# A change to a kernel

A Trainium2 kernel in raw Bass. Each change is traced through the code before it is run; then its result is given, and at the end why.

## The inputs

From the reference program:

~~~python
D_MODEL = 1024
BATCH = 1
SEQ = 512
DEPTH = 1
D_CONV = D_MODEL
CONV_A_WIDTH = 3
EXPAND = 2
D_INNER = EXPAND * D_MODEL
HEAD_DIM = 64
N_HEADS = D_INNER // HEAD_DIM
N_GROUPS = 4
D_STATE = 128
SSD_CONV_WIDTH = 4
CHUNK = 128
D_XBC = D_INNER + 2 * N_GROUPS * D_STATE
D_FF = 2816
FFN_CONV_WIDTH = 3
N_IN = 2 * D_MODEL + 3 * D_CONV + D_INNER + D_XBC + N_HEADS
EPS = 1e-5
DT_MIN = 1e-3
DT_MAX = 1e-1
HGRN_KDIM = 128
HGRN_VDIM = 128
HGRN_HEADS = D_MODEL // HGRN_KDIM
HGRN_WIDTH = HGRN_HEADS * HGRN_KDIM
GLA_CHUNK = 64
SG_CHUNK = 128
SG_GROUP_CH = 128
SG_GROUPS = D_MODEL // SG_GROUP_CH
SG_WIDTH = SG_GROUPS * SG_GROUP_CH
IN_SPLITS = (HGRN_WIDTH, HGRN_WIDTH, HGRN_WIDTH, HGRN_WIDTH, HGRN_WIDTH,
             SG_WIDTH, SG_WIDTH, SG_WIDTH, D_MODEL, D_MODEL)
IN_WIDTH = 5 * HGRN_WIDTH + 3 * SG_WIDTH + 2 * D_MODEL
RMS_EPS = 1e-6
LN_EPS = 1e-5
LB_FLOOR = 1e-20
_drawn_inputs = setup_inputs
def setup_inputs(seed=0):
    out = dict(first_inputs(seed))
    for name, value in second_inputs(seed + 1).items():
        if name != "x":
            out[name + "_2"] = value
    return out
def setup_inputs(seed=0):
    import zlib
    import numpy as np
    out = dict(_drawn_inputs(seed))
    spreads = {}
    factors = {'ssd_conv_b': 3.712,
     'd_skip': 7.921,
     'ssd_norm_w': 5.303,
     'norm_ffn_w': 3.828,
     'ffn_conv_b': 5.904,
     'gnorm_w_2': 4.373,
     'ln_w_2': 6.084,
     'ln_b_2': 30.778,
     'b_s_2': 2.825}
    for name, (base, spread) in spreads.items():
        noise = np.random.default_rng([zlib.crc32(name.encode()), seed]).standard_normal(out[name].shape)
        drawn = base * np.exp(spread * noise) if base else spread * noise
        out[name] = __import__('jax').numpy.asarray(drawn.astype(out[name].dtype))
    for name, factor in factors.items():
        out[name] = (out[name] * factor).astype(out[name].dtype)
    return out
~~~

## The kernel

This version passes the check below. Parts that the changes do not touch are left out, as marked.

~~~python
from contextlib import ExitStack
import numpy as np
import concourse.bass as bass
from concourse import mybir
P = 128
T = 512
D = 1024
KT = D // P
D_INNER = 2 * D
HEADS = 32
HEAD_DIM = 64
GROUPS = 4
D_STATE = 128
D_XBC = D_INNER + 2 * GROUPS * D_STATE
D_FF = 2816
FT = D_FF // P
# ... lines 17 to 21 left out
RAW_RING = 4
HI_RING = 3
AHEAD = 2
ACCS = 3
LEVELS = (64, 32, 16, 8, 4)
# ... lines 27 to 33 left out
GATE_A, GATE_S, B_A, C_A, V_A, Z, XBC = np.cumsum([0, D, D, D, D, D, D_INNER]).tolist()
# ... lines 35 to 75 left out
PROLOGUE = ([("v", j) for j in range(KT)] + [("f", 0), ("b", 0), ("q", 0), ("i", 0), ("u", 0), ("u", 1)])
# ... lines 77 to 87 left out
VISIT = [
# ... lines 89 to 113 left out
NLEV = len(LEVEL_STEP)
# ... lines 115 to 130 left out
def fourth_uses():
    out = []
    for h in range(KT):
        if h:
            out += [("stat", h - 1)]
        out += [("mix", j) for j in MIXES[h][:1]] + [("state", h, 0)]
        out += [("state", h, 1)] + [("mix", j) for j in MIXES[h][1:]]
# ... lines 138 to 143 stand in the diff
        keys += head_blocks(h)
    keys += [("pa", j) for j in range(KT)] + [("out", j) for j in range(KT)]
    return keys
# ... lines 147 to 156 left out
def build(nc, x_in, wall, par_in, consts_in, masks_in, ws_in, bs_in, spill, running, out):
    ctx = ExitStack()
    with ctx:
        base = [-(-nc.sbuf_base // 64) * 64]
        def place(name, shape, dtype, at):
            return nc.alloc_sbuf_tensor_at(name, shape, dtype, offset=at)
        def fixed(name, shape, dtype):
            size = int(np.prod(shape[1:])) * (1 if dtype == U8 else 4)
            at = base[0]
            base[0] += -(-size // 64) * 64
            return place(name, shape, dtype, at)
        def sem(name):
            return ctx.enter_context(nc.semaphore(name))
# ... lines 170 to 174 left out
        X = fixed("X", [P, KT, T], F32)
        act_at = base[0]
        u_high = fixed("u_high", [P, KT, T], F32R)
        u_low = fixed("u_low", [P, KT, T], F32R)
        par = fixed("par", [P, NPAR], F32)
        cst = fixed("cst", [P, 5, P], F32)
        ident, ones, upper = cst[:, 0], cst[:, 1], cst[:, 2]
        identR = fixed("identR", [P, P], F32R)
        masks = fixed("masks", [P, len(LEVELS), T], U8)
        tok_at = base[0]
# ... lines 185 to 189 left out
        eps = fixed("eps", [P, 4], F32)
        w_both = fixed("w_both", [P, KT], F32)
        sums = fixed("sums", [P, T], F32)
        F = base[0]
        K = 1024
        def pcol(name, k=0):
            return par[:, PCOL[name] + k:PCOL[name] + k + 1]
        M = place("M", [P, KT, T], F32, F)
        masks_f = place("masks_f", [P, len(LEVELS), T], F32, F)
# ... lines 199 to 203 left out
        t0 = F + 48 * K
# ... lines 205 to 213 left out
        xdt = place("xdt", [P, NCH, T], F32, t0 + 10 * K)
        xdec = place("xdec", [P, NCH - 1, T], F32, t0 + 18 * K)
        seg = place("seg", [P, 2, T], F32, t0 + 24 * K)
        cexp = place("cexp", [P, 2, T], F32, t0 + 28 * K)
        zs = place("zs", [P, 4, T], F32, t0 + 32 * K)
        gsum = place("gsum", [P, GROUPS, T], F32, t0 + 40 * K)
# ... lines 220 to 225 stand in the diff
        h1_raw = place("h1_raw", [P, T], F32, F + 88 * K)
        h1_conv = place("h1_conv", [P, T], F32, F + 90 * K)
        h3_raw = place("h3_raw", [P, T], F32, F + 92 * K)
        sq = place("sq", [P, 2, T], F32, F + 96 * K)
        sq_b = place("sq_b", [P, 2, T], F32, F + 100 * K)
# ... lines 231 to 237 stand in the diff
            at = zone[0]
            zone[0] += -(-int(np.prod(shape[1:])) * 4 // 32) * 32
            return place(name, shape, dtype, at)
        VG = here("VG", [P, KT, T])
        bh_at = zone[0]
        GB = here("GB", [P, KT, T])
        b_high = place("b_high", [P, KT, T], F32R, bh_at)
        SA = place("SA", [P, KT, T], F32, bh_at)
# ... lines 246 to 251 stand in the diff
        ga_at = zone[0]
        AG = here("AG", [P, 2, 2, 2, T])
        X2 = place("X2", [P, KT, T], F32, ga_at)
        R = here("R", [P, 4, T])
# ... lines 256 to 275 left out
        ps = [ctx.enter_context(nc.psum_tensor(f"bank{k}", [P, T], F32)) for k in range(8)]
        side = ps[ACCS:]
        landed = [sem(f"landed{s}") for s in range(RAW_RING)]
        hi_done, lo_done, block_done = sem("hi_done"), sem("lo_done"), sem("block_done")
        acc_free = [sem(f"acc_free{s}") for s in range(ACCS)]
        s_par, s_cst, s_masks, s_out = sem("s_par"), sem("s_cst"), sem("s_masks"), sem("s_out")
# ... lines 282 to 288 stand in the diff
            sem(f"dt_{k}") for k in "ln acum exp done turned tok".split())
        c_tap, c_silu = sem("conv_tap"), sem("conv_silu")
        s3_done, s3_free, st_done, st_taken, s_scaled = (
            sem(f"ssd_{k}") for k in "third third_free state state_taken scaled".split())
        s_min, s_exp, s_mat, s_y, s_ytaken = (sem(f"ssd_{k}") for k in "min exp mat y ytaken".split())
# ... lines 294 to 300 stand in the diff
        v_sum, v_cent, v_sq, v_added, v_rstd = (sem(f"ln_{k}") for k in "sum cent sq added rstd".split())
        visit = sem("visit")
        mx_scaled, mx_biased, mx_split = sem("mix_scaled"), sem("mix_biased"), sem("mix_split")
        t_done, t_free, f4_done, f4_free = sem("turn_done"), sem("turn_free"), sem("fourth_done"), sem("fourth_free")
        g_soft, g_log, g_low = sem("gate_soft"), sem("gate_log"), sem("gate_low")
        x_diff, x_exp, x_pair, x_mm, x_put = (sem(f"hg_{k}") for k in "diff exp pair mm put".split())
        e_key, e_tot, e_exp, e_mul = (sem(f"edge_{k}") for k in "key tot exp mul".split())
        o_mm, o_sq, o_rstd, o_taken, ya_split, n_split = (
            sem(k) for k in "o_mm o_sq o_rstd o_taken ya_split n_split".split())
# ... lines 310 to 321 left out
        def bank(key):
            return ps[TILE[key] % ACCS]
        def wait_block(eng, key):
            eng.wait_ge(block_done, AT[key] + 1)
        def wait_taken(eng, key):
            eng.wait_ge(acc_free[TILE[key] % ACCS], TILE[key] // ACCS + 1)
        def give(ins, key):
            ins.then_inc(acc_free[TILE[key] % ACCS], 1)
        def third_bank(use):
            return side[3 * (THIRD[use] % 2)]
        def wait_third(eng, use):
            eng.wait_ge(s3_done, THIRD[use] + 1)
            wait_for(eng, s3_free, THIRD[use])
        def wait_for(eng, s, count):
            if count > 0:
# ... lines 337 to 352 stand in the diff
                sp.dma_start(out.rearrange("(k p) t -> p k t", p=P)[:, k:k + 1], X2[:, k:k + 1]).then_inc(s_out, 16)
            sp.wait_ge(s_out, KT * 16)
        @block.tensor
        def _(pe):
            def wblock(key, moving, k0=0, k1=KT, first=0, at=0, start=True, stop=True, ready=None):
                xh, xl = moving
                n = AT[key]
                acc = bank(key)
                if k0 == first:
                    if start:
                        wait_for(pe, acc_free[TILE[key] % ACCS], TILE[key] // ACCS)
                    pe.wait_ge(lo_done, n + 1)
                for k in range(k0, k1):
                    if ready:
                        pe.wait_ge(ready[0], ready[1] + k + 1)
                    for j, (w, x) in enumerate(((w_high[:, n % HI_RING], xh), (w_high[:, n % HI_RING], xl),
                                                (w_low[:, n % RAW_RING], xh))):
                        ins = pe.matmul(acc[:], w[:, k], x[:, at + k],
                                        start=start and k == first and j == 0,
                                        stop=stop and k == KT - 1 and j == 2)
                if k1 == KT:
                    ins.then_inc(block_done, 1)
            def pair_blocks(first, second, moving, ready, base, stop=True, between=None):
                for key in (first, second):
                    wait_for(pe, acc_free[TILE[key] % ACCS], TILE[key] // ACCS)
                    pe.wait_ge(lo_done, AT[key] + 1)
                xh, xl = moving
                for k in range(KT):
                    pe.wait_ge(ready, base + k + 1)
                    for key in (first, second):
                        n = AT[key]
                        for j, (w, x) in enumerate(((w_high[:, n % HI_RING], xh), (w_high[:, n % HI_RING], xl),
                                                    (w_low[:, n % RAW_RING], xh))):
                            ins = pe.matmul(bank(key)[:], w[:, k], x[:, k], start=k == 0 and j == 0,
                                            stop=stop and k == KT - 1 and j == 2)
                        if k == KT - 1:
                            ins.then_inc(block_done, 1)
                    if between and k == KT // 2:
                        between()
            def stat(summed, squared, both=False):
                for part, (total, last) in enumerate(((sums, sq), (sums_b, sq_b))[:2 if both else 1]):
                    if part == 0:
                        pe.wait_ge(n_sum, summed)
                    pe.matmul(side[part][:], ones, total[:], start=True, stop=False)
                for part, (total, last) in enumerate(((sums, sq), (sums_b, sq_b))[:2 if both else 1]):
                    if part == 0:
                        pe.wait_ge(n_sq, squared)
                    pe.matmul(side[part][:], ones, last[:, (KT - 1) % 2], start=False, stop=True).then_inc(n_stat, 1)
            def turn(use, src, chunks):
                wait_for(pe, t_free, TURN[use])
                for n, c in enumerate(chunks):
                    ins = pe.transpose(side[2][:, n * P:(n + 1) * P], src[:, c * P:(c + 1) * P], ident)
                ins.then_inc(t_done, 1)
            def sum_of(use, src):
# ... lines 407 to 427 stand in the diff
            pe.wait_ge(d_done, 1)
            for j in range(3):
                for c in range(NCH):
                    k = j * NCH + c
                    pe.transpose(side[0][:, k * HEADS:(k + 1) * HEADS], dtw[:, j, c * P:(c + 1) * P],
                                 cst[0:HEADS, 0, 0:HEADS])
# ... lines 434 to 441 left out
            def turn_ssd(use, src, silu):
                pe.wait_ge(c_silu, silu + 1)
# ... lines 444 to 463 left out
            def head_y(g, h):
                n, j = 8 * g + h, h // 2
                rows = slice(HEAD_DIM * (h % 2), HEAD_DIM * (h % 2) + HEAD_DIM)
# ... lines 467 to 501 left out
            pair_blocks(("s_out", 0, 0), ("s_out", 1, 0), (y_high, y_low), y_split, 0, stop=False,
                        between=lambda: group_sum(GROUPS - 1))
            for key in S_OUT[2:]:
                half = key[2]
                wblock(key, (y_high, y_low), at=half * KT, start=half == 0, stop=half == 1,
# ... lines 507 to 529 stand in the diff
            def level(h, n):
                at = NLEV * h + n
                pe.wait_ge(x_pair, at + 1)
                wait_for(pe, x_put, at - 1)
# ... lines 534 to 605 left out
            for h in range(KT):
                blocks = head_blocks(h)
                steps = half_steps(h)
                for c, key in enumerate(blocks):
                    moving = (b_high, b_low) if key[0] == "pb" else U
                    if key == ("pb", 0):
                        pe.wait_ge(mx_split, KT)
                    wblock(key, moving)
                    for q in steps[2 * c] + steps[2 * c + 1]:
                        step(h, q)
            for j in range(KT):
# ... lines 617 to 623 stand in the diff
        def _(act):
            link = Chain(act, astep)
            def high(n):
                if n >= NBLK:
                    return
                act.wait_ge(landed[n % RAW_RING], 16 * (n // RAW_RING) + 16)
                wait_for(act, block_done, n - HI_RING + 1)
                act.activation(w_high[:, n % HI_RING], raw[:, n % RAW_RING], ACT.Copy).then_inc(hi_done, 1)
            def ahead(key):
                high(AT[key] + AHEAD)
            def evac(key, out, func=ACT.Copy, rows=P, **kw):
                wait_block(act, key)
                give(act.activation(out, bank(key)[0:rows], func, **kw), key)
            def power(out, src, stat, scale, bias):
# ... lines 638 to 649 stand in the diff
                if second is not None:
# ... lines 651 to 669 stand in the diff
            act.wait_ge(s_par, 16)
            evac(("dt", 0), dtw[:, 3], ACT.Identity, bias=par[0:HEADS, PCOL["dt_bias"]:PCOL["dt_bias"] + 1], rows=HEADS)
# ... lines 672 to 763 left out
            def cast_y(k):
# ... lines 765 to 770 left out
                act.activation(y_high[:, k], Y[:, k], ACT.Copy).then_inc(y_cast, 1)
# ... lines 772 to 774 left out
            for m, key in enumerate(S_OUT):
# ... lines 776 to 782 left out
                if m == 0:
# ... lines 784 to 788 left out
                    evac(("gate_s", KT - 1), sig_s[:, KT - 1], ACT.Sigmoid)
                    table[0] = "sigmoid"
            for j in range(KT):
                ahead(("o", j))
# ... lines 793 to 827 stand in the diff
            act.activation(lbc[:, 1], lbc[:, 1], ACT.Ln).then_inc(lb_a, 1)
            act.activation(lbc[:, 2], lbc[:, 2], ACT.Ln).then_inc(lb_a, 1)
            def gate_abs(h):
# ... lines 831 to 833 left out
                ks = [link.mark(act.activation(g[:, d], R[:, d], ACT.Abs)) for d in range(2)]
# ... lines 835 to 844 left out
            def gate_floor(h):
                g = AG[:, h % 2, :, 1]
                ks = []
# ... lines 848 to 864 left out
            def level_exp(h, n):
                if h >= KT:
                    return
                at = NLEV * h + n
                act.wait_ge(x_diff, at + 1)
                x = XL[:, at % 3]
                act.activation(x[:, 0], x[:, 0], ACT.Exp, scale=1.0 if n == 0 else -1.0)
# ... lines 872 to 879 stand in the diff
                    act.wait_ge(v_cent, k + 1)
                    wait_for(act, v_added, k - 1)
                    act.activation(ln_sq[k % 2], VG[:, k], ACT.Square).then_inc(v_sq, 1)
                if key == ("b", 0):
                    act.wait_ge(t_done, TURN[("mean",)] + 1)
                    act.activation(ln_a[:], side[2][:], ACT.Copy, scale=1.0 / D).then_inc(t_free, 1)
# ... lines 886 to 888 left out
                if key == ("q", 0):
                    ks = gate_abs(0)
# ... lines 891 to 893 left out
                if key == ("i", 0):
                    ks = gate_floor(0)
# ... lines 896 to 908 left out
            def end_of_head(h):
                silu, gelu, sigmoid = VISIT[h]
                direct = head_blocks(h)[7]
                def through(key, func):
                    at = place_of(key)
# ... lines 914 to 1002 left out
            for h in range(KT):
                first = {s[0]: key for key, s in zip(head_blocks(h), block_steps(h))}
# ... lines 1005 to 1020 left out
                        act.activation(SA[:, k], SA[:, k], ACT.Sigmoid).then_inc(visit, 1)
            act.preload_act_table_set(LOG_SET)
# ... lines 1023 to 1031 stand in the diff
            tt, stt, ts, cp = dve.tensor_tensor, dve.scalar_tensor_tensor, dve.tensor_scalar, dve.tensor_copy
            def low(n):
                if n >= NBLK:
                    return
                dve.wait_ge(hi_done, n + 1)
                tt(w_low[:, n % RAW_RING], raw[:, n % RAW_RING], w_high[:, n % HI_RING].bitcast(F32),
                   ALU.subtract).then_inc(lo_done, 1)
            def ahead(key):
                low(AT[key] + AHEAD)
            def split(value, high, lowp, done):
                link(cp(high, value))
                tt(lowp, value, high.bitcast(F32), ALU.subtract).then_inc(done, 1)
            def causal(out, x, taps, bias=None):
# ... lines 1045 to 1048 left out
                for s in range(1, len(taps)):
                    ins = stt(out[:, s:], x[:, :T - s], taps[-1 - s], out[:, s:], ALU.mult, ALU.add)
                    if s < len(taps) - 1:
                        link(ins)
                return ins
            link(dve.memset(eps[:, 0:1], EPS))
# ... lines 1055 to 1097 stand in the diff
                dve.wait_ge(a_split, j + 1)
            ahead(("dt", 0))
            dve.wait_ge(d_ln, 2)
            dt, acum, dec = dtw[:, 0], dtw[:, 1], dtw[:, 2]
            link(stt(dt, dtw[:, 3], 0.0, dtw[:, 4], ALU.max, ALU.add))
# ... lines 1103 to 1107 left out
            tt(dec.rearrange("h (c t) -> h c t", t=P), a4[:, :, P - 1:P].to_broadcast([HEADS, NCH, P]), a4,
               ALU.subtract).then_inc(d_acum, 1)
# ... lines 1110 to 1118 left out
            cp(decay_b[:].rearrange("p c h -> p (c h)"), side[1][:, 0:NCH * HEADS]).then_inc(d_tok, 1)
# ... lines 1120 to 1127 left out
            def conv(g, e):
# ... lines 1129 to 1191 left out
            def beside(g, i, turn):
# ... lines 1193 to 1211 left out
                if turn == 3:
# ... lines 1213 to 1216 left out
                    rows = {27: (0, 1), 28: (2, 3)} if g < 2 else {22: (0,), 23: (1,), 25: (2,), 26: (3,)}
# ... lines 1218 to 1234 left out
            for m, key in enumerate(S_OUT):
# ... lines 1236 to 1253 left out
                for j in (0, 1) if key[1] == 1 else (key[1],):
                    done = ("s_out", j, 1)
                    wait_block(dve, done)
                    give(tt(sums[:], sig_s[:, j], bank(done)[:], ALU.mult), done)
                    wait_taken(dve, done)
# ... lines 1259 to 1304 stand in the diff
            tt(lbc[:, 1], lbr, lbr, ALU.subtract).then_inc(lb_v, 1)
            dve.wait_ge(lb_a, 1)
            link(dve.reciprocal(lbc[:, 2], lbc[:, 1]))
            link(tt(lbc[:, 1], lbc[:, 1], lbc[:, 2], ALU.mult))
            link(tt(lbc[:, 0], lbc[:, 1], lbc[:, 1], ALU.subtract))
            link(ts(lbc[:, 5], lbc[:, 0], -1.0, 1.0, ALU.mult, ALU.add))
            link(cp(lbc[:, 1], lbc[:, 5]))
            ts(lbc[:, 2], lbc[:, 0], LB_FLOOR, 2.0 ** 40, ALU.max, ALU.mult).then_inc(lb_v, 1)
# ... lines 1313 to 1318 left out
            def gate_log(h):
                g, a = AG[:, h % 2, :, 1], AG[:, h % 2, :, 0]
                ks = []
# ... lines 1322 to 1343 left out
            def diff(h, n):
                if h >= KT:
                    return
                at = NLEV * h + n
                x = XL[:, at % 3]
                wait_for(dve, x_mm, at - 2)
                if 0 < n < NLEV - 1:
                    w = LEVELS[n - 1]
                    for d in range(2):
                        ag = AG[:, h % 2, d]
                        first, step = (0, T + w) if d == 0 else (w, T - w)
# ... lines 1355 to 1365 left out
            def pair(h, n):
                if h >= KT:
                    return
                at = NLEV * h + n
                dve.wait_ge(x_exp, at + 1)
# ... lines 1371 to 1374 left out
            def put(h, n):
                at = NLEV * h + n
                dve.wait_ge(x_mm, at + 1)
                if n == 0:
                    wait_for(dve, o_mm, h)
                wait_for(dve, x_put, at)
                scores, attc = (t.rearrange("p (c t) -> p c t", c=NCH) for t in (side[at % 2][:], att[:]))
                if n == 0:
                    tt(attc, scores, cst[:, 3:4].to_broadcast([P, NCH, P]), ALU.mult).then_inc(x_put, 1)
                elif n < NLEV - 1:
                    dve.copy_predicated(att[:], masks[:, n - 1], side[at % 2][:]).then_inc(x_put, 1)
                else:
                    ahead_of = XL[:, at % 3, 0]
                    link(tt(ahead_of.rearrange("p (c t) -> p c t", c=NCH), scores,
                            cst[:, 4:5].to_broadcast([P, NCH, P]), ALU.mult))
# ... lines 1390 to 1399 stand in the diff
                    if k == KT - 1:
                        dve.sem_inc(v_sum, 1)
                def add_square(k):
                    dve.wait_ge(v_sq, k + 1)
                    if k == 1:
                        tt(mixed[:], ln_sq[0], ln_sq[1], ALU.add).then_inc(v_added, 2)
                    elif k:
                        dve.wait_ge(v_added, k)
                        tt(mixed[:], mixed[:], ln_sq[k % 2], ALU.add).then_inc(v_added, 1)
# ... lines 1409 to 1411 left out
                if key == ("b", 0):
                    dve.wait_ge(t_free, TURN[("mean",)] + 1)
                    for k in range(KT):
                        tt(VG[:, k], VG[:, k], ln_a[:], ALU.subtract).then_inc(v_cent, 1)
# ... lines 1416 to 1440 left out
            def states(h, d):
# ... lines 1442 to 1444 left out
                for k, n in enumerate(order):
                    st = side[4][:, n * P:(n + 1) * P]
# ... lines 1447 to 1513 left out
            for h in range(KT):
                first = {s[0]: key for key, s in zip(head_blocks(h), block_steps(h))}
# ... lines 1516 to 1524 left out
            for j in range(KT):
# ... lines 1526 to 1532 left out
                link(tt(n_tmp[:], n_tmp[:], VG[:, j], ALU.add))
                split(n_tmp[:], u_high[:, j], u_low[:, j], n_split)
                dve.wait_ge(n_split, j + 1)
            for j in range(KT):
# ... lines 1537 to 1543 stand in the diff
        @block.gpsimd
        def _(pool):
# ... lines 1546 to 1548 left out
            for n in range(HEADS):
                if n >= 4:
                    pool.wait_ge(s_exp, 2 * (n - 4) + 1)
                    pool.wait_ge(s_min, n - 4 + 1)
                row = running[n:n + 1, :]
# ... lines 1554 to 1559 stand in the diff
            for k in range(0, KT, 2):
                pool.dma_start(scratch[:, k:k + 2], X[:, k:k + 2]).then_inc(s_spill, 16)
            pool.wait_ge(s_spill, 16 * KT // 2)
            pool.wait_ge(o_sq, KT)
            for k in range(0, KT, 2):
                pool.dma_start(X2[:, k:k + 2], scratch[:, k:k + 2]).then_inc(s_back, 16)
# ... lines 1566 to 1578 left out
def weight_block(w, key):
    name, j = key[:2]
    w_in, w2 = w["w_in"][0], w["w_in_2"][0]
    def cut(m, at, k0=0):
        return m[k0 * P:(k0 + KT) * P, at:at + P].reshape(KT, P, P).transpose(1, 0, 2)
    first = dict(conv_c=C_A, conv_v=V_A, conv_b=B_A, gate_a=GATE_A, gate_s=GATE_S, ssd_b=XBC + D_INNER,
# ... lines 1585 to 1633 left out
    spill = nc.dram_tensor("residual", (D, T), F32, kind="Internal").ap()
# ... lines 1635 to 1639 left out
~~~

## The check

Each version is built for the chip and then run in the instruction-level simulator with its race detector on. The run must end, and the outputs must be finite and agree with the reference within bounds. A version can fail by a data race, a semaphore race, a deadlock, NaN or inf, wrong values, a read of memory that it has not written, or a refusal by the build. The simulator fills memory that was never written with NaN and refuses most reads of bytes that still belong to an earlier tile.

## Change 1, to the kernel above

~~~diff
--- before.py
+++ after.py
@@ -138,6 +138,9 @@
     out += [("stat", KT - 1)]
     return {k: n for n, k in enumerate(out)}
 TURN, FOURTH = turns(), fourth_uses()
+EARLY, MIXED, FFN_ROWS, SECOND_EARLY, SECOND = range(5)
+LATE = 2
+V_EARLY = 4
 def stream():
     keys = first_stream() + PROLOGUE
     for h in range(KT):
@@ -220,6 +223,8 @@
         rows_of = [place(f"rows{k}", [P, T], F32, at) for k, at in enumerate((acum_at, acum_at + 2 * K, F + 112 * K, F + 114 * K))]
         Btok = place("Btok", [P, NCH, P], F32, t0 + 48 * K)
         sig_s = place("sig_s", [P, KT, T], F32, t0 + 48 * K)
+        early_high = place("early_high", [P, KT, T], F32R, t0 + 16 * K)
+        early_low = place("early_low", [P, KT, T], F32R, t0 + 32 * K)
         y_low = place("y_low", [P, 2 * KT, T], F32R, act_at)
         f_high = place("f_high", [P, FT, T], F32R, F)
         f_low = place("f_low", [P, FT, T], F32R, F + 44 * K)
@@ -231,7 +236,7 @@
         scaled = place("scaled", [P, 2, T], F32, F + 104 * K)
         rs = place("rs", [P, T], F32, F + 108 * K)
         sums_b = place("sums_b", [P, T], F32, F + 110 * K)
-        rs_b = place("rs_b", [P, T], F32, F + 112 * K)
+        rs_b = place("rs_b", [P, T], F32, tok_at)
         n_tmp = place("n_tmp", [P, T], F32, tok_at)
         zone = [F]
         def here(name, shape, dtype=F32):
@@ -246,6 +251,8 @@
         bl_at = zone[0]
         UG = here("UG", [P, KT, T])
         b_low = place("b_low", [P, KT, T], F32R, bl_at)
+        n_high_rows = place("n_high_rows", [P, KT, T], F32R, bh_at)
+        n_low_rows = place("n_low_rows", [P, KT, T], F32R, bl_at)
         ya_high = place("ya_high", [P, KT, T], F32R, bl_at)
         Ya = place("Ya", [P, KT, T], F32, x_at)
         ya_low = place("ya_low", [P, KT, T], F32R, x_at)
@@ -282,7 +289,8 @@
         s_x = [sem(f"s_x{k}") for k in range(KT // 2)]
         vstep, astep = sem("vstep"), sem("astep")
         s_init, s_fin = sem("s_init"), sem("s_fin")
-        n_sq, n_odd, n_sum, n_stat, n_root, n_prod = (sem(f"norm_{k}") for k in "sq odd sum stat root prod".split())
+        n_sq, n_sum, n_stat, n_root, n_prod = (sem(f"norm_{k}") for k in "sq sum stat root prod".split())
+        v_gelu, s_moved = sem("v_gelu"), sem("s_moved")
         n_scaled, n_high, s_split = sem("norm_scaled"), sem("norm_high"), sem("s_split")
         a_used, a_split = sem("a_used"), sem("a_split")
         d_ln, d_acum, d_exp, d_done, d_turned, d_tok = (
@@ -294,7 +302,7 @@
         s_rows, s_row = sem("ssd_rows"), [sem(f"ssd_row{k}") for k in range(4)]
         z_done, y_gated, g_sq, g_sum, g_root = (sem(k) for k in "z_done y_gated g_sq g_sum g_root".split())
         y_normed, y_cast, y_split, m_split = (sem(k) for k in "y_normed y_cast y_split m_split".split())
-        f_conv, f_silu, f_used, f_split = (sem(f"mlp_{k}") for k in "conv silu used split".split())
+        f_conv, f_silu, f_split = (sem(f"mlp_{k}") for k in "conv silu split".split())
         x_added, x_scaled = sem("x_added"), sem("x_scaled")
         s_ws, s_spill, s_back = sem("s_ws"), sem("s_spill"), sem("s_back")
         lb_a, lb_v = sem("lb_a"), sem("lb_v")
@@ -337,16 +345,19 @@
                 eng.wait_ge(s, count)
         @block.sync
         def _(sp):
-            for k in range(0, KT, 2):
+            def load_x(k):
                 sp.dma_start(X[:, k:k + 2], x_in.rearrange("(k p) t -> p k t", p=P)[:, k:k + 2]).then_inc(s_x[k // 2], 16)
-                if k == 0:
-                    sp.dma_start(cst[:], consts_in).then_inc(s_cst, 16)
+            load_x(0)
             sp.dma_start(par[:], par_in).then_inc(s_par, 16)
             for n in range(NBLK):
                 if n >= RAW_RING:
                     sp.wait_ge(block_done, n - RAW_RING + 1)
                 sp.dma_start(raw[:, n % RAW_RING], wall[n].rearrange("p (k c) -> p k c", k=KT)).then_inc(landed[n % RAW_RING], 16)
-                if n == RAW_RING - 1:
+                if n == 1:
+                    for k in range(2, KT, 2):
+                        load_x(k)
+                    sp.dma_start(cst[:], consts_in).then_inc(s_cst, 16)
+                if n == 2 * RAW_RING:
                     sp.dma_start(masks_f[:], masks_in).then_inc(s_masks, 16)
             for k in range(KT):
                 sp.wait_ge(s_fin, k + 1)
@@ -407,21 +418,17 @@
                 wait_for(pe, t_free, TURN[use])
                 pe.matmul(side[2][:], ones, src, start=True, stop=True).then_inc(t_done, 1)
             U = (u_high, u_low)
-            pe.wait_ge(s_cst, 16)
-            for k in range(KT):
-                if k % 2 == 0:
-                    pe.wait_ge(n_sq, k // 2 + 1)
-                else:
-                    pe.wait_ge(n_odd, k // 2 + 1)
-                pe.matmul(side[0][:], ones, (sq if k % 2 == 0 else sq_b)[:, k // 2 % 2],
-                          start=k == 0, stop=k == KT - 1).then_inc(n_stat, 1)
-            for j in range(KT):
-                if j == 0:
-                    pair_blocks(("conv_c", j), ("conv_v", j), U, s_split, 0)
-                else:
-                    wblock(("conv_c", j), U)
-                    wblock(("conv_v", j), U)
-                wblock(("conv_b", j), U)
+            def first_norm():
+                pe.wait_ge(s_cst, 16)
+                stat(KT - 1, KT)
+            EARLY_ROWS = (early_high, early_low)
+            pair_blocks(("conv_c", 0), ("conv_v", 0), EARLY_ROWS, s_split, KT * EARLY)
+            first_norm()
+            wblock(("conv_b", 0), EARLY_ROWS)
+            for j in range(1, KT):
+                for name in ("conv_c", "conv_v", "conv_b"):
+                    wblock((name, j), EARLY_ROWS if j < LATE else U,
+                           ready=(s_split, KT * MIXED) if (name, j) == ("conv_c", LATE) else None)
             wblock(("dt", 0), U)
             for j in range(KT):
                 wblock(("gate_a", j), U)
@@ -507,23 +514,24 @@
                        ready=(y_split, KT) if key[1] == 0 else None)
             for j in range(KT):
                 wblock(("o", j), (m_high, m_low), ready=None if j else (m_split, 0))
-            stat(KT - 1, KT // 2 + KT)
-            for j in range(FT):
-                if j == 0:
-                    pair_blocks(("up1", j), ("up3", j), U, s_split, KT)
-                else:
-                    wblock(("up1", j), U)
-                    wblock(("up3", j), U)
+            pair_blocks(("up1", 0), ("up3", 0), U, s_split, KT * FFN_ROWS, between=lambda: stat(2 * (KT - 1), 2 * KT))
+            for j in range(1, FT):
+                wblock(("up1", j), U)
+                wblock(("up3", j), U)
             for j in range(KT):
                 for part in range(3):
                     k0 = 0 if part < 2 else 3 * KT - FT
                     at = part * KT if part < 2 else FT - KT
                     wblock(("down", j, part), (f_high, f_low), k0=k0, first=k0, at=at, start=part == 0, stop=part == 2,
                            ready=None if j else (f_split, at))
-            stat(2 * (KT - 1), KT // 2 + 2 * KT, both=True)
-            pair_blocks(("v", 0), ("v", 1), U, s_split, 2 * KT)
+            pair_blocks(("v", 0), ("v", 1), U, s_split, KT * SECOND_EARLY,
+                        between=lambda: stat(3 * (KT - 1), 3 * KT, both=True))
+            N = (n_high_rows, n_low_rows)
             for key in PROLOGUE[2:]:
-                wblock(key, U)
+                if key == ("u", 0):
+                    pe.wait_ge(s_moved, 16 * 4)
+                moving = U if key[0] == "u" or key in PROLOGUE[:V_EARLY] else N
+                wblock(key, moving, ready=(s_split, KT * SECOND) if key == ("v", V_EARLY) else None)
                 if key == ("f", 0):
                     pe.wait_ge(v_sum, 1)
                     sum_of(("mean",), mixed[:])
@@ -617,7 +625,7 @@
                 wblock(("pa", j), (ya_high, ya_low), ready=None if j else (ya_split, 0))
             for j in range(KT):
                 wblock(("out", j), U, ready=None if j else (n_split, 0))
-            stat(3 * (KT - 1), KT // 2 + 3 * KT)
+            stat(4 * (KT - 1), 4 * KT)
         def lbcol(k, d, h):
             return lbc[:, k, d * KT + h:d * KT + h + 1]
         @block.scalar
@@ -638,12 +646,12 @@
                 act.wait_ge(n_stat, stat)
                 link(act.activation(out[:], src, ACT.Ln, scale=scale, bias=bias))
                 act.activation(out[:], out[:], ACT.Exp, scale=-0.5).then_inc(n_root, 1)
-            def highs(n):
-                for k in range(KT):
-                    act.wait_ge(n_scaled, n * KT + k + 1)
-                    act.activation(u_high[:, k], scaled[:, k % 2], ACT.Copy).then_inc(n_high, 1)
+            def cast(n, k, out):
+                act.wait_ge(n_scaled, n * KT + k + 1)
+                act.activation(out[:, k], scaled[:, k % 2], ACT.Copy).then_inc(n_high, 1)
             def square(n, j, x, second=None):
-                act.wait_ge(x_added, n * KT + j + 1)
+                if n:
+                    act.wait_ge(x_added, (n - 1) * KT + j + 1)
                 if j > 1:
                     act.wait_ge(n_sum, n * (KT - 1) + j - 1)
                 ins = act.activation(sq[:, j % 2], x, ACT.Square)
@@ -651,19 +659,27 @@
                     ins = act.activation(sq_b[:, j % 2], x, ACT.Square, scale=second)
                 ins.then_inc(n_sq, 1)
             act.preload_act_table_set(LOG_SET)
-            for k in range(0, KT, 2):
-                act.wait_ge(s_x[k // 2], 16)
-                if k >= 4:
-                    act.wait_ge(n_stat, k - 3)
-                act.activation(sq[:, k // 2 % 2], X[:, k], ACT.Square).then_inc(n_sq, 1)
-            high(0)
+            for k in range(KT):
+                cast(EARLY, k, early_high)
+                square(0, k, X[:, k])
+                if k < 2:
+                    high(k)
+            high(2)
             act.wait_ge(s_init, 1)
-            power(rs, side[0][:], KT, 1.0 / D, eps[:, 0:1])
-            high(1)
-            highs(0)
+            power(rs, side[0][:], 1, 1.0 / D, eps[:, 0:1])
+            for k in range(2):
+                cast(MIXED, k, u_high)
+            at = 2
             for j in range(KT):
                 for c, name in enumerate(("conv_c", "conv_v", "conv_b")):
-                    ahead((name, j))
+                    if (name, j) != ("conv_c", 0):
+                        ahead((name, j))
+                    if j < LATE:
+                        if name != "conv_c":
+                            for k in range(at, min(at + 2, KT)):
+                                cast(MIXED, k, u_high)
+                            at += 2
+                        continue
                     wait_for(act, a_used, j - 1)
                     evac((name, j), stage[:, j % 2, c])
             ahead(("dt", 0))
@@ -793,35 +809,41 @@
                 if j == 0:
                     act.preload_act_table_set(LOG_SET)
                 else:
-                    square(0, j - 1, X[:, j - 1])
-            square(0, KT - 1, X[:, KT - 1])
-            power(rs, side[0][:], KT + 1, 1.0 / D, eps[:, 0:1])
-            highs(1)
+                    cast(FFN_ROWS, j - 1, u_high)
+                    square(1, j - 1, X[:, j - 1])
+            cast(FFN_ROWS, KT - 1, u_high)
+            square(1, KT - 1, X[:, KT - 1])
             for j in range(FT):
                 ahead(("up1", j))
-                wait_for(act, f_used, 2 * j - 1)
-                evac(("up1", j), h1_raw[:])
+                if j == 0:
+                    power(rs, side[0][:], 2, 1.0 / D, eps[:, 0:1])
                 ahead(("up3", j))
                 act.wait_ge(f_conv, j + 1)
                 act.activation(h1_conv[:], h1_conv[:], ACT.Silu).then_inc(f_silu, 1)
-                wait_for(act, f_used, 2 * j)
-                evac(("up3", j), h3_raw[:])
             for j in range(KT):
                 for part in range(3):
                     ahead(("down", j, part))
                 if j == 0:
                     act.preload_act_table_set(LOG_SET)
                 else:
-                    square(1, j - 1, X[:, j - 1], pcol("final_norm_w", j - 1))
-            square(1, KT - 1, X[:, KT - 1], pcol("final_norm_w", KT - 1))
-            act.wait_ge(n_stat, KT + 3)
+                    cast(SECOND_EARLY, j - 1, u_high)
+                    square(2, j - 1, X[:, j - 1], pcol("final_norm_w", j - 1))
+            cast(SECOND_EARLY, KT - 1, u_high)
+            square(2, KT - 1, X[:, KT - 1], pcol("final_norm_w", KT - 1))
+            ahead(("v", 0))
+            act.wait_ge(n_stat, 4)
             link(act.activation(rs[:], side[0][:], ACT.Ln, scale=1.0 / D, bias=eps[:, 0:1]))
             act.activation(rs_b[:], rs[:], ACT.Exp, scale=-1.0).then_inc(n_root, 1)
             link(act.activation(rs[:], rs[:], ACT.Exp, scale=-0.5))
             act.wait_ge(n_prod, 1)
             link(act.activation(rs_b[:], rs_b[:], ACT.Ln, scale=1.0 / D, bias=eps[:, 1:2]))
             act.activation(rs_b[:], rs_b[:], ACT.Exp, scale=-0.5).then_inc(n_root, 1)
-            highs(2)
+            ahead(("v", 1))
+            for k in range(4):
+                cast(SECOND, k, n_high_rows)
+            ahead(("v", 2))
+            for k in range(4, KT):
+                cast(SECOND, k, n_high_rows)
             act.wait_ge(lb_v, 1)
             act.activation(lbc[:, 1], lbc[:, 1], ACT.Exp).then_inc(lb_a, 1)
             act.wait_ge(lb_v, 2)
@@ -872,8 +894,13 @@
                 act.activation(x[:, 1], x[:, 1], ACT.Exp, scale=-1.0 if n == 0 else 1.0).then_inc(x_exp, 1)
             ks = None
             for c, key in enumerate(PROLOGUE):
-                ahead(key)
-                if c:
+                if c > 2:
+                    ahead(key)
+                if c == V_EARLY:
+                    for k in range(V_EARLY):
+                        wait_taken(act, ("v", k))
+                        act.activation(VG[:, k], VG[:, k], ACT.Gelu_apprx_tanh).then_inc(v_gelu, 1)
+                elif c > V_EARLY:
                     before = PROLOGUE[c - 1]
                     evac(before, place_of(before), ACT.Gelu_apprx_tanh if before[0] == "v" else ACT.Copy)
                 def ln_square(k):
@@ -1023,9 +1050,9 @@
             for j in range(KT):
                 ahead(("out", j))
                 if j:
-                    square(2, j - 1, X2[:, j - 1])
-            square(2, KT - 1, X2[:, KT - 1])
-            power(rs, side[0][:], KT + 4, 1.0 / D, eps[:, 1:2])
+                    square(3, j - 1, X2[:, j - 1])
+            square(3, KT - 1, X2[:, KT - 1])
+            power(rs, side[0][:], 5, 1.0 / D, eps[:, 1:2])
         @block.vector
         def _(dve):
             link = Chain(dve, vstep)
@@ -1055,43 +1082,81 @@
             link(dve.memset(eps[:, 1:2], RMS_EPS))
             link(dve.memset(eps[:, 3:4], -0.5 * float(np.log(P))))
             dve.memset(eps[:, 2:3], LN_EPS).then_inc(s_init, 1)
-            for k in range(1, KT, 2):
-                dve.wait_ge(s_x[k // 2], 16)
-                if k >= 5:
-                    dve.wait_ge(n_stat, k - 3)
-                tt(sq_b[:, k // 2 % 2], X[:, k], X[:, k], ALU.mult).then_inc(n_odd, 1)
-            low(0)
-            def normed(n, root, weight, x, r, between=None):
-                def finish(k):
-                    dve.wait_ge(n_high, n * KT + k + 1)
-                    tt(u_low[:, k], scaled[:, k % 2], u_high[:, k].bitcast(F32), ALU.subtract).then_inc(s_split, 1)
-                dve.wait_ge(n_root, root)
-                for k in range(KT):
-                    if k > 1:
-                        dve.wait_ge(s_split, n * KT + k - 1)
-                    stt(scaled[:, k % 2], x[:, k], weight(k), r[:], ALU.mult, ALU.mult).then_inc(n_scaled, 1)
-                    if k:
-                        finish(k - 1)
-                    elif between:
-                        between()
-                finish(KT - 1)
+            def finish(n, k, high, lowp):
+                dve.wait_ge(n_high, n * KT + k + 1)
+                tt(lowp[:, k], scaled[:, k % 2], high[:, k].bitcast(F32), ALU.subtract).then_inc(s_split, 1)
+            def early(n, k, weight, high, lowp):
+                wait_for(dve, s_split, n * KT + k - 1)
+                ts(scaled[:, k % 2], X[:, k], weight, None, ALU.mult).then_inc(n_scaled, 1)
+            def rooted(n, k, weight, r, high, lowp):
+                wait_for(dve, s_split, n * KT + k - 1)
+                stt(scaled[:, k % 2], X[:, k], weight, r[:], ALU.mult, ALU.mult).then_inc(n_scaled, 1)
+            def add_squares(n, k, both=False):
+                dve.wait_ge(n_sq, n * KT + k + 1)
+                for total, s in ((sums, sq), (sums_b, sq_b))[:2 if both else 1]:
+                    ins = tt(total[:], s[:, 0] if k == 1 else total[:], s[:, k % 2], ALU.add)
+                    if not both or total is sums_b:
+                        ins.then_inc(n_sum, 2 if k == 1 else 1)
+                        dve.wait_ge(n_sum, n * (KT - 1) + k + 1)
             dve.wait_ge(s_par, 16)
-            normed(0, 1, lambda k: pcol("norm_mix_w", k), X, rs, lambda: low(1))
+            first = (early_high, early_low)
+            for k in range(KT):
+                if k % 2 == 0:
+                    dve.wait_ge(s_x[k // 2], 16)
+                early(EARLY, k, pcol("norm_mix_w", k), *first)
+                if k:
+                    finish(EARLY, k - 1, *first)
+                if 2 <= k:
+                    add_squares(0, k - 1) if k < KT else None
+                if k < 2:
+                    low(k)
+            finish(EARLY, KT - 1, *first)
+            low(2)
+            U = (u_high, u_low)
+            def mixed_row(k):
+                rooted(MIXED, k, pcol("norm_mix_w", k), rs, *U)
+                if k:
+                    finish(MIXED, k - 1, *U)
+                if k == KT - 1:
+                    finish(MIXED, k, *U)
+            def under_root(key, out):
+                wait_block(dve, key)
+                give(tt(out, bank(key)[:], rs[:], ALU.mult), key)
+                wait_taken(dve, key)
+            dve.wait_ge(n_root, 1)
+            for k in range(2):
+                mixed_row(k)
             link(tt(w_both[:], par[:, PCOL["final_norm_w"]:PCOL["final_norm_w"] + KT],
                     par[:, PCOL["norm_w_2"]:PCOL["norm_w_2"] + KT], ALU.mult))
-            dve.wait_ge(s_cst, 16)
-            link(cp(identR[:], ident))
-            dve.wait_ge(s_masks, 16)
-            link(cp(masks[:], masks_f[:]))
+            at = 2
             for j in range(KT):
                 st = stage[:, j % 2]
-                ahead(("conv_c", j))
+                if j:
+                    ahead(("conv_c", j))
                 ahead(("conv_v", j))
-                wait_taken(dve, ("conv_v", j))
+                if j < LATE:
+                    under_root(("conv_c", j), st[:, 0])
+                    under_root(("conv_v", j), st[:, 1])
+                else:
+                    wait_taken(dve, ("conv_v", j))
                 link(tt(conv_p[:], st[:, 0], st[:, 1], ALU.mult))
                 link(causal(conv_o[:], conv_p[:], [pcol("conv_a_w", k * KT + j) for k in range(3)]))
+                if j < LATE:
+                    for k in range(at, min(at + 2, KT)):
+                        mixed_row(k)
+                    at += 2
                 ahead(("conv_b", j))
-                wait_taken(dve, ("conv_b", j))
+                if j < LATE:
+                    under_root(("conv_b", j), st[:, 2])
+                    for k in range(at, min(at + 2, KT)):
+                        mixed_row(k)
+                    at += 2
+                else:
+                    wait_taken(dve, ("conv_b", j))
+                if j == LATE:
+                    link(cp(identR[:], ident))
+                    dve.wait_ge(s_masks, 16)
+                    link(cp(masks[:], masks_f[:]))
                 tt(conv_o[:], conv_o[:], st[:, 2], ALU.mult).then_inc(a_used, 1)
                 dve.wait_ge(a_used, j + 1)
                 split(conv_o[:], a_high[:, j], a_low[:, j], a_split)
@@ -1259,46 +1324,63 @@
                     link(tt(M[:, j], M[:, j], sums[:], ALU.add))
                     split(M[:, j], m_high[:, j], m_low[:, j], m_split)
                     dve.wait_ge(m_split, j + 1)
-            def residual(n, j, key, x, both=False):
+            def residual(n, j, key, x, both=False, rows=None, weight=None):
+                if j and rows is not None:
+                    finish(rows, j - 1, *U)
                 if j >= 2:
-                    k = j - 1
-                    dve.wait_ge(n_sq, KT // 2 + n * KT + k + 1)
-                    for total, s in ((sums, sq), (sums_b, sq_b))[:2 if both else 1]:
-                        ins = tt(total[:], s[:, 0] if k == 1 else total[:], s[:, k % 2], ALU.add)
-                        if not both or total is sums_b:
-                            ins.then_inc(n_sum, 2 if k == 1 else 1)
-                            dve.wait_ge(n_sum, n * (KT - 1) + k + 1)
+                    add_squares(n, j - 1, both)
                 wait_block(dve, key)
                 give(tt(x[:, j], x[:, j], bank(key)[:], ALU.add), key)
                 wait_taken(dve, key)
                 dve.sem_inc(x_added, 1)
+                if rows is not None:
+                    early(rows, j, weight, *U)
+                    if j == KT - 1:
+                        finish(rows, j, *U)
             for j in range(KT):
                 ahead(("o", j))
-                residual(0, j, ("o", j), X)
-            normed(1, 2, lambda k: pcol("norm_ffn_w", k), X, rs)
+                residual(1, j, ("o", j), X, rows=FFN_ROWS, weight=pcol("norm_ffn_w", j))
             for j in range(FT):
                 ahead(("up1", j))
-                wait_taken(dve, ("up1", j))
+                if j == 0:
+                    dve.wait_ge(n_root, 2)
+                under_root(("up1", j), h1_raw[:])
                 taps = [pcol("ffn_conv_w", k * FT + j) for k in range(3)]
                 link(causal(h1_conv[:], h1_raw[:], taps, pcol("ffn_conv_b", j)))
                 dve.sem_inc(f_conv, 1)
-                dve.sem_inc(f_used, 1)
                 ahead(("up3", j))
-                wait_taken(dve, ("up3", j))
+                under_root(("up3", j), h3_raw[:])
                 dve.wait_ge(f_silu, j + 1)
-                tt(h1_conv[:], h1_conv[:], h3_raw[:], ALU.mult).then_inc(f_used, 1)
-                dve.wait_ge(f_used, 2 * j + 2)
+                link(tt(h1_conv[:], h1_conv[:], h3_raw[:], ALU.mult))
                 split(h1_conv[:], f_high[:, j], f_low[:, j], f_split)
                 dve.wait_ge(f_split, j + 1)
             for j in range(KT):
                 for part in range(3):
                     ahead(("down", j, part))
-                residual(1, j, ("down", j, 2), X, both=True)
+                residual(2, j, ("down", j, 2), X, both=True, rows=SECOND_EARLY, weight=w_both[:, j:j + 1])
+            ahead(("v", 0))
             dve.wait_ge(n_root, 3)
             tt(rs_b[:], rs_b[:], side[1][:], ALU.mult).then_inc(n_prod, 1)
             dve.wait_ge(n_root, 4)
             link(tt(rs_b[:], rs_b[:], rs[:], ALU.mult))
-            normed(2, 4, lambda k: w_both[:, k:k + 1], X, rs_b)
+            ahead(("v", 1))
+            def v_under_roots(k):
+                wait_block(dve, ("v", k))
+                give(tt(VG[:, k], bank(("v", k))[:], rs_b[:], ALU.mult), ("v", k))
+            N = (n_high_rows, n_low_rows)
+            for k in range(2):
+                v_under_roots(k)
+            for k in range(KT):
+                rooted(SECOND, k, w_both[:, k:k + 1], rs_b, *N)
+                if k:
+                    finish(SECOND, k - 1, *N)
+                if k == 3:
+                    ahead(("v", 2))
+                if k == 5:
+                    v_under_roots(2)
+            finish(SECOND, KT - 1, *N)
+            ahead(("v", 3))
+            v_under_roots(3)
             for k in range(KT):
                 stt(X[:, k], X[:, k], pcol("final_norm_w", k), rs[:], ALU.mult, ALU.mult).then_inc(x_scaled, 1)
             lbr = par[:, PCOL["lower_bounds_2"]:PCOL["lower_bounds_2"] + 2 * KT]
@@ -1390,10 +1472,14 @@
                     tt(att[:], att[:], ahead_of, ALU.add).then_inc(x_put, 1)
             link(dve.memset(ext[1][:, 0:1], 0.0))
             for c, key in enumerate(PROLOGUE):
-                ahead(key)
-                if c and PROLOGUE[c - 1][0] == "v":
-                    k = c - 1
-                    wait_taken(dve, ("v", k))
+                if c >= V_EARLY:
+                    ahead(key)
+                ks = range(V_EARLY) if c == V_EARLY else [c - 1] if c > V_EARLY and PROLOGUE[c - 1][0] == "v" else []
+                for k in ks:
+                    if k < V_EARLY:
+                        dve.wait_ge(v_gelu, k + 1)
+                    else:
+                        wait_taken(dve, ("v", k))
                     if k:
                         ins = tt(mixed[:], VG[:, 0] if k == 1 else mixed[:], VG[:, k], ALU.add)
                         link(ins)
@@ -1537,7 +1623,7 @@
                 ahead(("out", j))
                 if j == 0:
                     dve.wait_ge(s_back, 16 * KT // 2)
-                residual(2, j, ("out", j), X2)
+                residual(3, j, ("out", j), X2)
             dve.wait_ge(n_root, 5)
             for k in range(KT):
                 stt(X2[:, k], X2[:, k], pcol("final_norm_w_2", k), rs[:], ALU.mult, ALU.mult).then_inc(s_fin, 1)
@@ -1554,6 +1640,11 @@
                 pool.dma_start(rows_of[n % 4][:], bass.AP(row.tensor, row.offset, [[0, P], [1, T]])).then_inc(s_row[n % 4], 16)
             wait_block(pool, ("v", 0))
             pool.dma_start(ws_t[:], ws_in).then_inc(s_ws, 16)
+            wait_block(pool, ("v", V_EARLY - 1))
+            pool.wait_ge(s_split, KT * SECOND + KT)
+            for k in range(0, KT, 4):
+                pool.dma_start(u_high[:, k:k + 4], n_high_rows[:, k:k + 4]).then_inc(s_moved, 16)
+                pool.dma_start(u_low[:, k:k + 4], n_low_rows[:, k:k + 4]).then_inc(s_moved, 16)
             pool.wait_ge(x_scaled, KT)
             pool.dma_start(bs_row[:], bs_in).then_inc(s_ws, 16)
             scratch = spill.rearrange("(k p) t -> p k t", p=P)
~~~

### Trace

1. Hunks in order.
- New constants: EARLY to SECOND are 0..4, LATE=2, V_EARLY=4.
- New SBUF: `early_high` (t0+16K), `early_low` (t0+32K). `rs_b` moves to `tok_at`. `n_high_rows` is at `bh_at`, `n_low_rows` at `bl_at`.
- Semaphores: `n_odd` and `f_used` go; `v_gelu` and `s_moved` come.
- Sync: X rows 2.. and `cst` load after block 1, masks after block 8.
- PE: the first blocks run on unscaled rows, with the statistic between; likewise `up1`/`up3` and `v`. Blocks v4 to i use N, and u waits `s_moved`.
- ACT: `cast` replaces `highs`; evacuations under the root move to DVE; `ahead` calls are spread out, and the prologue calls it only for `c > 2`.
- DVE: `early`, `rooted`, `finish`, `add_squares`, `under_root`, `v_under_roots`; the prologue calls `ahead` only from `c >= V_EARLY`.
- Pool: four SBUF copies of N into U.

2. Space. Each early buffer is 8·512·4 = 16 KiB. With t0 = F+48K they cover F+64K..F+80K and F+80K..F+96K, ending where `sq` starts. `masks_f` takes F..F+10K. The homes of `stage`, `conv_p`, `conv_o`, `a_high` and `a_low` are left out, so overlap with them cannot be judged here.

3. First loop, trips k=0, 1, 2, 7. DVE `early(0)` raises `n_scaled` to 1; ACT casts, squares, and does `high(0)`; DVE `low(0)` waits `hi_done` 1. At k=1 `finish(0)` waits `n_high` 1, which is met. At k=2 `add_squares(0,1)` waits `n_sq` 2 and raises `n_sum` by 2; ACT `square(0,2)` waits `n_sum` 1. At k=7 `add_squares(0,6)` waits `n_sq` 7 and brings `n_sum` to 7. PE `stat(7, 8)` gets both. Can slot `scaled[k%2]` be overwritten too soon? `wait_for(dve, s_split, n * KT + k - 1)` holds it until `finish(k-2)`, which had itself waited for the cast.

4. `dve.wait_ge(s_cst, 16)` is gone before `cp(identR[:], ident)`. DVE has passed `n_root` 1, which follows `n_stat` 1, which PE raised after `pe.wait_ge(s_cst, 16)`. The order holds through that chain.

5. Do the `high` and `low` calls meet in the conv phase? ACT: `high(2)`, casts 0 and 1 of MIXED, `high(3)`, casts 2,3, `high(4)`, casts 4,5, `high(5)`, `high(6)`, casts 6,7, `high(7)`. DVE: `low(2)`, rows 0,1, `low(3)`, rows 2,3, `low(4)`, rows 4,5, `low(5)`, `low(6)`, rows 6,7, `low(7)`. Each `low(n)` comes after the rows that ACT needs before `high(n)`. `high(6)` waits `block_done` 4: block 3 needs `lo_done` 4 and bank 0 given by DVE. No cycle. Block 6 waits `s_split` 8+8 = 16, reached at row 7.

6. `acc_free` is now raised by DVE for j<2 and by ACT after. Block 6 may start in bank 0 only after `acc_free[0]` reaches 2, so ACT's third increment is ordered behind DVE's second.

7. FFN. `residual(1, j)` does `finish(j-1)`, `add_squares(1, j-1)`, the add, then `early(j)`. ACT `cast(FFN_ROWS, j-1)` follows `ahead(("o", j))`, and `high` there waits only for blocks before o_j. The last trip gives `n_sum` 14, `n_sq` 16, `s_split` 24. PE reaches the `between` at k=4 and raises `n_stat` to 2. ACT does `ahead(up1,0)` before `power`, and DVE does its own before `n_root` 2. `under_root` reads one PSUM and one SBUF input, which the PSUM page of the Trainium skill permits for VectorE. `f_used` leaves no wait behind: DVE now writes and reads `h1_raw` and `h3_raw` itself.

8. Down. `n_sum` reaches 21, `n_sq` 24, `s_split` 32; `stat(..., both=True)` brings `n_stat` to 4. ACT waits 4, and `n_root` runs 3, 4 with DVE's `n_prod` between. These agree.

9. The second entry, with V = AT[v0] and v_j at V+j (the stream appends PROLOGUE in order; AT's definition itself is left out). Block highs on ACT:
- `ahead(("down", 7, 2))`: `high(V+1)`.
- `ahead(("v", 0))`: `high(V+2)`.
- `ahead(("v", 1))`: `high(V+3)`, then casts 0..3 of SECOND.
- `ahead(("v", 2))`: `high(V+4)`, then casts 4..7.
- Next instruction: `act.wait_ge(lb_v, 1)`.
The next `high` is in the prologue loop under `if c > 2: ahead(key)`, whose c=3 gives `high(V+5)`.

10. The same stretch on DVE: `ahead(("v", 0))` is `low(V+2)`; then `n_root` 3 and 4; `ahead(("v", 1))` is `low(V+3)`; `v_under_roots(0)`, `(1)`; rooted rows with `ahead(("v", 2))` = `low(V+4)` at k=3 and `v_under_roots(2)` at k=5. `high(V+4)` waits `block_done` V+2 (v1 done), so k=3 passes. At k=5 v2 needs `lo_done` V+3, present. `finish(SECOND, 7)` gets cast 7. All satisfied so far.

11. Then DVE runs `ahead(("v", 3))`, which is `low(V+5)`: `dve.wait_ge(hi_done, n + 1)` wants `hi_done` V+6. Who has raised it so far? By step 9 ACT stands at V+5 increments, `high(V+4)` being the last. `high(V+5)` lies behind `act.wait_ge(lb_v, 1)`.

12. Can `lb_v` be raised earlier? The first printed increment is `tt(lbc[:, 1], lbr, lbr, ALU.subtract).then_inc(lb_v, 1)` on DVE. It follows `ahead(("v", 3))`, `v_under_roots(3)` and the `x_scaled` loop, and the diff's last line `lbr = ...` joins it directly. DVE is in that wait and cannot reach it. ACT waits for `lb_v` from DVE, and DVE waits for `hi_done` from ACT. In the version before, both engines called `ahead(("v", ...))` only after the lower-bound exchange, so the cycle is new.

13. Does another engine break it? PE can run v3 (`lo_done` V+4 is present) and v4 once its rows are split, but neither raises `lb_v` or `hi_done`. Sync and pool raise neither. No timing matters.

14. The remaining places, briefly. Pool's copies wait `s_split` 40, reached at `finish(SECOND, 7)`, and v3 done; `s_moved` reaches 64 over four transfers, matching `16 * 4`. The homes of `ws_t` and `mixed` are left out.

15. Weighing. The printed lines show no race up to the second entry; overlaps in left-out placements stay possible only. The cycle of steps 11 and 12 is certain on every schedule. The forecast is a hang: ACT stopped at `lb_v` 1, and DVE at `hi_done` for block v5.

Verdict before the run: it deadlocks (chance of passing: 3 in 100).

### Result

The version deadlocked.

~~~text
DeadlockException: Deadlock detected!
simulate(): machine quiescent with 55 timeline(s) still parked — deadlock:
  core 0 I-10760: parked on SemWait { wait: SyncWait { sync_type: semaphore, id: 175, ant_name: Some("lb_v"), wait_mode: sem_ge_imm, wait_value: Some(1), wait_reg: None }, receive_overhead_ns: 8 }
  core 0 I-14187: parked on SemWait { wait: SyncWait { sync_type: semaphore, id: 104, ant_name: Some("hi_done"), wait_mode: sem_ge_imm, wait_value: Some(187), wait_reg: None }, receive_overhead_ns: 7 }
[cut]
~~~

## Trying a fix

Steps 9 to 12 found it. ACT is parked at `lb_v` 1; DVE is parked in `ahead(("v", 3))` at `hi_done` 187, step 11's V+6, hence V = 181. ACT must call `ahead(("v", 3))` before `act.wait_ge(lb_v, 1)` and not repeat it in the prologue.

~~~diff
--- before.py
+++ after.py
@@ -845,4 +845,5 @@
             for k in range(4, KT):
                 cast(SECOND, k, n_high_rows)
+            ahead(("v", 3))
             act.wait_ge(lb_v, 1)
             act.activation(lbc[:, 1], lbc[:, 1], ACT.Exp).then_inc(lb_a, 1)
@@ -895,5 +896,5 @@
             ks = None
             for c, key in enumerate(PROLOGUE):
-                if c > 2:
+                if c >= V_EARLY:
                     ahead(key)
                 if c == V_EARLY:
~~~

`high(V+5)` waits for v2, whose weights, rows and bank are ready before DVE reaches `low(V+5)`, so the cycle opens. Both prologue loops now start at `high(V+6)` and `low(V+6)`, so no block is cast twice. The remaining risk is a race hidden behind the hang: `ws_t` is loaded once v0 is done, while `scaled` and `rs_b` are still in use, and its home is left out. A pass is more likely than not. Chance of passing: 77 in 100.

The patched version passed the check.

The patched version passed the check, but was not run on a chip. The run confirms that the two hunks together cure the hang; neither was tested alone. Nothing of the change is given up: ScalarE makes one cast earlier, and no wait is added. By the printed lines VectorE could be mended instead, by dropping its `ahead(("v", 3))` and starting its prologue calls at c=3; that was not run. The `ws_t` risk rested on a left-out home; no race was reported.

## Why change 1 failed

An engine must not wait, ahead of its own increment in a handshake, for a count that its partner raises only after waiting for that increment. The waits in `low` and on `lb_v` set that rule here. Before the change the exchange stood ahead of both prologue loops, so their lookahead calls stayed paired.

A chip would be expected to hang too (not run): the waits are real semaphore waits, and the Trainium skill's page on debugging hangs lists an unsatisfiable set of semaphore waits as a cause.

The trace in hindsight. The forecast was right, and steps 9 to 12 decided it. V = 181 was taken from the message's own count, so that number is no separate test of the trace's count. Steps 2, 9 and 14 mark left-out lines: the homes of some buffers, the definition of `AT`, and the homes of `ws_t` and `mixed`. The result agrees with the order assumed for `AT`, without proving it; the patched version's pass speaks for the placements only in the simulator. No second fault showed once the cycle was gone.

To carry over. When lookahead calls on two engines that feed each other are moved across a handshake between the same engines, count the calls on each side of it: before the increment that the producer waits for, the consumer must not look further ahead than the producer does before that wait.
